# A change to a kernel

A Trainium2 kernel in raw Bass. Each change is traced through the code before it is run; then its result is given, and at the end why.

## The inputs

From the reference program:

~~~python
D_MODEL = 1024
BATCH = 1
SEQ = 128
DEPTH = 2
DEC_BATCH = 1
DEC_SEQ = 128
PAST_LEN = 128
GRID_W = 64
GLA_HEADS = 4
GLA_DK = 64
GLA_DV = 128
GLA_KEY = GLA_HEADS * GLA_DK
GLA_VAL = GLA_HEADS * GLA_DV
GLA_GATE_RANK = 16
GLA_GATE_NORM = 16.0
GLA_CHUNK = 64
CONV_CH = 256
CONV_WIDTH = 31
NA_HEADS = 4
NA_HD = 64
NA_DIM = NA_HEADS * NA_HD
NA_WIN_ROWS = 8
NA_WIN_COLS = 16
NA_QBLOCK = 16
NA_KBLOCK = NA_QBLOCK + NA_WIN_COLS
MIX_WIDTH = GLA_VAL + CONV_CH + NA_DIM
IN_SPLITS = (GLA_KEY, GLA_KEY, GLA_VAL, GLA_VAL, 2 * GLA_GATE_RANK, 2 * CONV_CH, NA_DIM, NA_DIM, NA_DIM)
IN_WIDTH = 2 * GLA_KEY + 2 * GLA_VAL + 2 * GLA_GATE_RANK + 2 * CONV_CH + 3 * NA_DIM
N_EXPERTS = 64
TOP_K = 8
N_GROUPS = 8
TOPK_GROUPS = 4
EXPERT_DIM = 256
SHARED_DIM = 256
ROUTED_SCALE = 2.5
MOE_BLOCK = 128
EPS = 1e-6
kernel_name = 'hybrid_gla_conv_natten_moe_diffusion_step'
~~~

The reference program's inputs, by name, type and shape:

~~~text
x_prompt: float32 [1, 128, 1024]
x_sample: float32 [1, 128, 1024]
state_gla: float32 [1, 2, 2, 4, 64, 128]
cache_na_k: float32 [1, 2, 4, 128, 64]
cache_na_v: float32 [1, 2, 4, 128, 64]
c: float32 [1, 1024]
c_ctx: float32 [1024]
w_ada: float32 [2, 1024, 6144]
b_ada: float32 [2, 6144]
norm_mix: float32 [2, 1024]
norm_ffn: float32 [2, 1024]
w_in: float32 [2, 1024, 2848]
gla_w_gate: float32 [2, 2, 16, 256]
gla_b_gate: float32 [2, 2, 256]
gla_out_norm: float32 [2, 128]
conv_dw: float32 [2, 31, 256]
conv_dw_b: float32 [2, 256]
conv_ln_g: float32 [2, 256]
conv_ln_b: float32 [2, 256]
conv_pw: float32 [2, 256, 256]
na_q_norm: float32 [2, 64]
na_k_norm: float32 [2, 64]
na_rpb: float32 [2, 4, 15, 31]
w_out: float32 [2, 1024, 1024]
router_w: float32 [2, 1024, 64]
router_bias: float32 [2, 64]
exp_w_gate: float32 [2, 64, 1024, 256]
exp_w_up: float32 [2, 64, 1024, 256]
exp_w_down: float32 [2, 64, 256, 1024]
sh_w_gate: float32 [2, 1024, 256]
sh_w_up: float32 [2, 1024, 256]
sh_w_down: float32 [2, 256, 1024]
~~~

## The kernel

This version passes the check below. Parts that the changes do not touch are left out, as marked.

~~~python
import concourse.bass as bass
from concourse import mybir
F32 = mybir.dt.float32
BF16 = mybir.dt.bfloat16
ALU = mybir.AluOpType
ACT = mybir.ActivationFunctionType
AX = mybir.AxisListType
P = 128
D = 1024
KT = D // P
DEPTH = 2
STREAMS = 2
HEADS = 4
DK = 64
DV = 128
PAIRS = HEADS // 2
RANK = 16
CONV_CH = 256
TAPS = 31
HALO = TAPS // 2
GRID_W = 64
WIN_ROWS = 8
WIN_COLS = 16
RPB_COLS = 2 * WIN_COLS - 1
RPB_HEAD = (2 * WIN_ROWS - 1) * RPB_COLS
IN_WIDTH = 2848
EXPERTS = 64
GROUPS = 8
PER_GROUP = EXPERTS // GROUPS
TOP_K = 8
TOP_GROUPS = 4
FF = 256
ROUTED_SCALE = 2.5
EPS = 1e-6
LEVELS = 7
NEVER = -1e30
SLOTS = 4
SLOT = 3 * KT * FF
ADA_CHUNKS = 12
ADA_FIRST = 4
IN_CHUNKS = [(1536, 544), (0, 512), (512, 512), (2080, 768), (1024, 512)]
OUT_CHUNKS = 2
PRE_SLOTS = 3
C_ADA = len(IN_CHUNKS)
C_OUT = C_ADA + ADA_CHUNKS
C_SH = C_OUT + OUT_CHUNKS
PRE = C_SH + 1
ADA_LATER = ADA_CHUNKS - ADA_FIRST
ADA_EARLY = 5
ADA_GLA = 9
UNITS_IN = [(0, 0, 2 * RANK, True, None)] + [(0, 2 * RANK + P * j, P, True, None) for j in range(4)]
UNITS_IN += [(1, P * j, P, True, None) for j in range(4)]
UNITS_IN += [(2, 0, 512, False, st) for st in range(STREAMS)]
UNITS_IN += [(3, c0, w, False, st) for st in range(STREAMS) for c0, w in ((0, 512), (512, 256))]
UNITS_IN += [(4, 0, 512, False, st) for st in range(STREAMS)]
LAST_UNIT = [max(u for u, unit in enumerate(UNITS_IN) if unit[0] == c) for c in range(len(IN_CHUNKS))]
PROJ_BANKS = (2, 3, 6, 7)
STORES = 4
TILE = 32
WIDTHS = [(4,), (1, 1, 1, 1), (2, 2), (3, 1), (2, 2), (1, 1, 1, 1), (3, 1), (2, 2), (2, 2), (1, 1, 1, 1),
          (3, 1), (2, 2), (2, 2), (1, 1, 1, 1), (3, 1), (2, 2), (2, 2), (3, 1), (1, 1, 1, 1), (2, 2), (3, 1),
          (2, 1, 1), (2, 2), (3, 1), (2, 2), (1, 1, 1, 1)]
PASSES = len(WIDTHS)
WIDE = [sum(ws.count(w) for ws in WIDTHS) for w in range(5)]
def placed():
    at = {w: sum(WIDE[w + 1:]) for w in range(1, 5)}
    experts = []
    for ws in WIDTHS:
        first = 0
        experts.append([])
        for w in ws:
            experts[-1].append((at[w], first, w))
            at[w] += 1
            first += w
    return experts
PLACED = placed()
LOADED = [(p, r) for p, experts in enumerate(PLACED) for r, first, w in experts]
EXPERT_PASS = [p for p, r in LOADED]
assert sorted(r for p, r in LOADED) == list(range(EXPERTS)) and all(sum(ws) == P // TILE for ws in WIDTHS)
LEFT_ROUNDS = 2
R_DW, R_DWB, R_LNG, R_LNB, R_ON, R_QN, R_KN, R_END = 0, 31, 32, 33, 34, 35, 36, 37
SIGNALS = """x_loaded c_loaded const_set const_step matrices c_sig c_step first_in0 first_in1
first_in2 first_in3 first_done first_kept first_bias bias_next small_in vec_in norm_in attn_in shared_in chunk_in0 chunk_in1 chunk_in2
gate_in0 gate_in1 gate_in2 gate_in3 down_in0 down_in1 down_in2 down_in3 act_step dve_step ada_done ada_kept bias_in square_done var_ready
root_ready mod_shown h_ready hT_shown hT_ready vec_shown vec_ready proj_done proj_kept z_shown la_log la_ready
conv_sig tap conv_ready convT_shown ctok_ready convB_shown conv_neg cact_ready pw_shown cat_conv nq_ready
kco_ready nT_shown nT_ready bias_ready scores_shown max_ready p_exp p_ready pT_shown pT_ready pv_shown cat_na
gg_sig decay_shown E_ready X_ready pair_shown masked att_ready o_shown go_ready goT_shown cat_gla st_pre
st_exp kd_ready st_shown st_kept mix_shown x_mid logits_shown scored g2_shown g2_kept stored y_out hs1 hs2 hs3 ordered tables_shown
tables_kept sorted_shown order_ready
rest1 rest2 chosen_ready counted places sh_gu sh_silu sh_act sh_turned sh_kept sh_done G_ready
S_ready X_shown X_kept gu_done silu_done act_done turned turn_kept Y_shown Y_kept scattered left_in left_base left_hot left_G left_Xs
left_Xk left_gu left_silu left_act left_turned left_kept left_Ys left_Yk left_done""".split()
def rpb_window(rpb, layer, head, half):
    flat = rpb.rearrange("l h r c -> l (h r c)")
    first = head * RPB_HEAD + (WIN_ROWS - 2 + half) * RPB_COLS + (WIN_COLS - 1) - (GRID_W - 1)
    row = flat[layer, first:first + 1]
    ap = [list(d) for d in row.ap]
    return bass.AP(row.tensor, row.offset, [[1, GRID_W], [RPB_COLS, 2], [1, GRID_W]])
def expert_slot(e):
    return (e + 2) % SLOTS
def build(nc, A):
    def sb(name, shape, dt=F32):
        return nc.alloc_sbuf_tensor(name, shape, dt)
    s = {name: nc.alloc_semaphore(name) for name in SIGNALS}
    ring = sb("ring", [P, SLOTS, SLOT])
    x = sb("x", [P, STREAMS, D])
    ada = sb("ada", [P, ADA_CHUNKS, P])
    h = sb("h", [P, STREAMS, D])
    gbc = sb("gbc", [P, D])
    hT = sb("hT", [P, KT, STREAMS * P])
    mid = sb("mid", [P, 5120])
    qT = mid[:, 0:512].rearrange("p (a n) -> p a n", a=PAIRS)
    kT = mid[:, 512:1024].rearrange("p (a n) -> p a n", a=PAIRS)
    v = mid[:, 1024:2048].rearrange("p (s n) -> p s n", s=STREAMS)
    gg = mid[:, 2048:3072].rearrange("p (s n) -> p s n", s=STREAMS)
    la = mid[:, 3072:4096].rearrange("p (s a n) -> p s a n", s=STREAMS, a=2)
    ci = mid[:, 4096:5120].rearrange("p (a n) -> p a n", a=4)
    lrT = sb("lrT", [33, STREAMS * P])
    nax = sb("nax", [P, STREAMS, 3 * HEADS * DK])
    cat = sb("cat", [P, KT, STREAMS * P])
    sm = sb("sm", [P, 256])
    ident = sb("ident", [P, P])
    flip = sb("flip", [P, P])
    pick = sb("pick", [P, 4, STREAMS, P])
    mf = sb("mf", [P, LEVELS + 1, P])
    mb = sb("mb", [P, LEVELS + 1, P])
    suf = sb("suf", [P, 2, P])
    maskf = sb("maskf", [P, LEVELS + 1, P], BF16)
    maskb = sb("maskb", [P, LEVELS, P], BF16)
    maskr = sb("maskr", [P, P])
    tri8 = sb("tri8", [P, GROUPS, GROUPS])
    zero = sb("zero", [P, P])
    cs = sb("cs", [P, KT, 32])
    craw = sb("craw", [P, 3, 2, KT])
    vec = sb("vec", [R_END, CONV_CH])
    vecT = sb("vecT", [P, 2, R_END])
    wg = sb("wg", [33, 2 * HEADS * DK])
    s0 = sb("s0", [P, 2, HEADS, DV])
    gk = sb("gk", [P, DK])
    wpw = sb("wpw", [P, 2, CONV_CH])
    wr = sb("wr", [P, KT, EXPERTS])
    rbias = sb("rbias", [P, EXPERTS])
    hpad = sb("hpad", [P, 2, STREAMS, P + 2 * HALO])
    gate = sb("gate", [P, STREAMS, EXPERTS])
    ones = sb("ones", [P, P])
    wanted = sb("wanted", [P, LEFT_ROUNDS * P])
    caps = sb("caps", [P, EXPERTS])
    expert_no = sb("expert_no", [P, EXPERTS])
    class Scratch:
        def __init__(self, base):
            self.base, self.at = base, 0
        def take(self, n):
            self.at += n
            return self.base[:, self.at - n:self.at]
# ... lines 156 to 174 left out
    E = h[:, :, :].rearrange("p s (l n) -> p s l n", n=P)
    X = hT[:, :, :].rearrange("p k n -> p (k n)").rearrange("p (b l n) -> p b l n", b=2, n=P)
# ... lines 177 to 188 left out
    Y = hTf[:, 0:D]
    tmf = tm[:].rearrange("p l n -> p (l n)")
    G = [tmf[:, 128 * b:128 * (b + 1)].bitcast(BF16).rearrange("p (s n) -> p s n", s=STREAMS)
         for b in range(2)]
    S = tmf[:, 384:640].rearrange("p (s n) -> p s n", s=STREAMS)
# ... lines 194 to 196 left out
    biased = naf[:, 128:256].rearrange("p (s n) -> p s n", s=2)
    chosen = naf[:, 256:384].rearrange("p (s n) -> p s n", s=2)
    top = naf[:, 384:512].rearrange("p (s g n) -> p s g n", s=2, n=8)
    ties = naf[:, 1092:1220].rearrange("p (s g n) -> p s g n", s=2, n=8)
    beats = naf[:, 1220:1348].rearrange("p (s g n) -> p s g n", s=2, n=8)
    grp = naf[:, 640:656].rearrange("p (s g) -> p s g", s=2)
    place = naf[:, 700:828].rearrange("p (s e) -> p s e", s=2)
    load = naf[0:EXPERTS, 836:900]
    left_i = naf[0:EXPERTS, 900:964].bitcast(mybir.dt.int32)
    any_left = naf[0:EXPERTS, 692:693]
    any_left_i = naf[0:EXPERTS, 693:694].bitcast(mybir.dt.int32)
    own_load = naf[0:EXPERTS, 1092:1156]
    own_key = naf[0:EXPERTS, 1156:1220]
    keys = naf[0:EXPERTS, 1220:1284]
    order = naf[0:EXPERTS, 1284:1348]
    order_i = naf[0:EXPERTS, 1348:1412].bitcast(mybir.dt.int32)
    load_rank = naf[0:EXPERTS, 1412:1413]
    sel = naf[:, 964:1092].rearrange("p (s e) -> p s e", s=2)
    rank, best = (naf[:, at:at + 16].rearrange("p (s n) -> p s n", s=2) for at in (656, 672))
    tot = naf[:, 688:690]
    ps = nc.alloc_psum_tensor("ps", [P, 8, 512], F32)
    def bank(b, lo=0, hi=512):
        return ps[:, b, lo:hi]
    const_steps = [0]
    def step(ins):
        const_steps[0] += 1
        ins.then_inc(s["const_step"], 1)
    def steps_done(eng):
        eng.wait_ge(s["const_step"], const_steps[0])
    def keep(view, cond, fill, base, pattern, mult):
        step(nc.gpsimd.affine_select(out=view, in_=view, compare_op=cond, fill=fill, base=base,
                                     pattern=pattern, channel_multiplier=mult))
    def number(view, pattern, base=0, mult=0):
        step(nc.gpsimd.iota(view, pattern, base=base, channel_multiplier=mult,
                            allow_small_or_imprecise_dtypes=True))
    def halves(lv):
        w = P >> (lv + 1)
        return ([t[:, lv, :].rearrange("p (b a r) -> p b a r", a=2, r=w)[:, :, a, :]
                 for t in (mf, mb, maskf, maskb)] for a in range(2))
    def ada_product(w, out):
        for kt in range(KT):
            for c in range(4):
                last = nc.tensor.matmul(out[32 * c:32 * (c + 1), :], cs[:, kt, :], w[:, kt, P * c:P * (c + 1)],
                                        start=(kt == 0), stop=(kt == KT - 1))
        return last
    def ada_weights(slot):
        return ring[:, slot, 0:KT * 512].rearrange("p (k n) -> p k n", k=KT)
    def ada_columns(which, n):
        return A["w_ada"][which, :, 512 * n:512 * (n + 1)].rearrange("(p k) n -> p k n", k=KT)
    def load_bias(eng, which, lo, hi, sem):
        for c in range(4):
            eng.dma_start(ada[32 * c + 2:32 * c + 3, lo:hi, :],
                          A["b_ada"][bass.ds(which, 1), :].rearrange("l (n c m) -> l n c m", c=4, m=P)[:, lo:hi, c, :])\
               .then_inc(sem, 16)
    CONSTANTS = ((cs, 0.0), (ident, 0.0), (flip, 0.0), (pick, 0.0), (mf, 1.0), (mb, 1.0), (suf, 1.0), (maskf, 1.0),
                 (maskb, 1.0), (maskr, 0.0), (tri8, 1.0), (zero, 0.0), (s0, 0.0), (wg, 0.0), (lrT, 1.0), (hpad, 0.0),
                 (ones, 1.0)) + tuple(
                     (caps[:, sum(WIDE[w + 1:]):sum(WIDE[w:])], float(TILE * w)) for w in range(1, 5))
    first_in = [s["first_in0"], s["first_in1"], s["first_in2"], s["first_in3"]]
    with nc.Block() as block:
        @block.gpsimd
        def _(pool):
            number(wanted[:], [[1, LEFT_ROUNDS * P]])
            number(expert_no[:], [[0, EXPERTS]], mult=1)
            pool.wait_ge(s["const_set"], len(CONSTANTS))
            keep(ident[:], ALU.not_equal, 1.0, 0, [[-1, P]], 1)
            keep(flip[:], ALU.not_equal, 1.0, -(P - 1), [[1, P]], 1)
            for c in range(4):
                for st in range(STREAMS):
                    keep(pick[:, c, st, :], ALU.not_equal, 1.0, -(32 * c + st), [[0, P]], 1)
            keep(mf[:, LEVELS, :], ALU.is_ge, 0.0, 0, [[1, P]], -1)
            keep(mb[:, LEVELS, :], ALU.is_ge, 0.0, 0, [[-1, P]], 1)
            keep(suf[:, 0, :], ALU.is_ge, 0.0, -1, [[-1, P]], 1)
            keep(suf[:, 1, :], ALU.is_ge, 0.0, -1, [[1, P]], -1)
            step(nc.gpsimd.memset(maskf[:, LEVELS, :], 0.0))
            rows = [maskr[64 * half:64 * half + 64, :].rearrange("p (r k) -> p r k", k=GRID_W) for half in range(2)]
            for half in range(2):
                steps_done(pool)
                keep(rows[half][:, :, 0:48], ALU.is_ge, NEVER, -(GRID_W - 1 - 8), [[0, 2], [1, 48]], 1)
            steps_done(pool)
            keep(tri8[:], ALU.is_ge, 0.0, -1, [[1, GROUPS], [-1, GROUPS]], 0)
            steps_done(pool)
            for c in range(4):
                for st in range(STREAMS):
                    keep(pick[:, c, st, :], ALU.not_equal, 1.0, -(32 * c + 2), [[0, P]], 1)
            keep(maskf[:, LEVELS, :], ALU.not_equal, 2.0, 0, [[-1, P]], 1)
            for half in range(2):
                steps_done(pool)
                keep(rows[half][:, :, 16:64], ALU.is_ge, NEVER, GRID_W - 1 + 7 - 16, [[0, 2], [-1, 48]], -1)
            steps_done(pool)
        @block.sync
        def _(sp):
            sp.dma_start(craw[:, 0, 0, :], A["c_ctx"].rearrange("(p k) -> p k", k=KT)).then_inc(s["c_loaded"], 16)
            sp.dma_start(craw[:, 0, 1, :], A["c"][0].rearrange("(p k) -> p k", k=KT)).then_inc(s["c_loaded"], 16)
            for n in range(ADA_FIRST):
                sp.dma_start(ada_weights(n), ada_columns(0, n)).then_inc(first_in[n], 16)
            for st, name in ((0, "x_prompt"), (1, "x_sample")):
                sp.dma_start(x[:, st, :], A[name][0]).then_inc(s["x_loaded"], 16)
            sp.wait_ge(s["x_loaded"], 32)
        @block.tensor
        def _(pe):
            pe.wait_ge(s["c_step"], 1)
            for n in range(ADA_FIRST):
                pe.wait_ge(first_in[n], 16)
                ada_product(ada_weights(n), ps[:, n, 0:P]).then_inc(s["first_done"], 1)
        @block.scalar
        def _(act):
            act.wait_ge(s["c_loaded"], 32)
            nc.scalar.activation(craw[:, 1], craw[:, 0], ACT.Sigmoid).then_inc(s["c_sig"], 1)
            for n in range(ADA_FIRST):
                act.wait_ge(s["first_done"], n + 1)
                nc.scalar.copy(ada[:, n, :], ps[:, n, 0:P]).then_inc(s["first_kept"], 1)
            act.wait_ge(s["first_kept"], ADA_FIRST)
            load_bias(act, 0, 0, ADA_FIRST, s["first_bias"])
            act.wait_ge(s["first_bias"], 64)
        @block.vector
        def _(dve):
            for t, val in CONSTANTS:
                nc.vector.memset(t[:], val).then_inc(s["const_set"], 1)
            dve.wait_ge(s["c_sig"], 1)
            dve.wait_ge(s["const_set"], 1)
            nc.vector.tensor_tensor(cs[:, :, 0:2].rearrange("p k s -> p s k"), craw[:, 0], craw[:, 1],
                                    ALU.mult).then_inc(s["c_step"], 1)
    def dma_in(eng, out, in_, sem):
        eng.dma_start(out, in_).then_inc(sem, 16)
    def pre_slot(n):
        return n % PRE_SLOTS
    def pre_loaded(eng, n):
        eng.wait_ge(chunk_in[pre_slot(n)], 16 * (n // PRE_SLOTS + 1))
    def load_gate_up(eng, slot, weights, sem):
        for j, w in enumerate(weights):
            dma_in(eng, slot[:, KT * FF * j:KT * FF * (j + 1)].rearrange("p (k n) -> p k n", k=KT),
                   w.rearrange("(p k) n -> p k n", k=KT), sem)
    def load_down(eng, slot, w, sem):
        dma_in(eng, slot[:, 2 * KT * FF:SLOT].rearrange("p (j n) -> p j n", j=2),
               w.rearrange("(p j) n -> p j n", j=2), sem)
    def gate_up(slot, k):
        return slot[:, 0:2 * KT * FF].rearrange("p (a k n) -> p a k n", a=2, k=KT)[:, :, k, :]
    def down(slot, j, half):
        return slot[:, 2 * KT * FF:SLOT].rearrange("p (j n) -> p j n", j=2)[:, j, 512 * half:512 * (half + 1)]
    def chunk_used(eng, n):
        if n < C_ADA:
            eng.wait_ge(s["proj_done"], LAST_UNIT[n] + 1)
        elif n < C_OUT:
            eng.wait_ge(s["ada_done"], n - C_ADA + 1)
        elif n < C_SH:
            eng.wait_ge(s["mix_shown"], 2 * (n - C_OUT + 1))
        else:
            eng.wait_ge(s["sh_done"], STREAMS)
# ... lines 346 to 348 left out
    N_SMALL, N_VEC, N_ATTN = 18, 8, 2 * HEADS + 2
# ... lines 350 to 352 left out
    with nc.Block() as block:
# ... lines 354 to 411 left out
            def gate_up_free(k):
                slot = expert_slot(k)
                if k >= SLOTS:
                    sp.wait_ge(s["gu_done"], EXPERT_PASS[k - SLOTS] + 1)
                elif slot < PRE_SLOTS:
                    chunk_used(sp, max(n for n in range(PRE) if pre_slot(n) == slot))
                else:
                    sp.wait_ge(s["st_kept"], 1)
                    sp.wait_ge(s["go_ready"], STREAMS)
                    sp.wait_ge(s["stored"], 16 * STORES * (layer + 1))
# ... lines 422 to 436 left out
        def rsqrt_dve(dve, link, k, ss, v, r0, t, r, scale):
            nc.vector.tensor_scalar(v, ss, scale, EPS, ALU.mult, ALU.add).then_inc(s["var_ready"], 1)
            dve.wait_ge(s["root_ready"], k + 1)
            link(nc.vector.tensor_tensor(t, r0, r0, ALU.mult))
            link(nc.vector.tensor_tensor(t, t, v, ALU.mult))
            link(nc.vector.tensor_scalar(t, t, -0.5, 1.5, ALU.mult, ALU.add))
            link(nc.vector.tensor_tensor(r, r0, t, ALU.mult))
        def rsqrt_act(act, link, k, v, r0):
            act.wait_ge(s["var_ready"], k + 1)
            link(nc.scalar.activation(r0, v, ACT.Ln))
            nc.scalar.activation(r0, r0, ACT.Exp, scale=-0.5).then_inc(s["root_ready"], 1)
        def numbers(k, part):
            at, n = ((0, 2), (20, 16), (10, 2), (100, 4), (120, 4), (140, 2))[k]
            return sm[:, at + n * part:at + n * (part + 1)]
        N_IN, N_QK, N_CONV, N_GLA, N_FFN = 0, 1, 2, 3, 5
# ... lines 452 to 470 left out
        def ada_bank(m):
            return bank(m % 2 if m < ADA_EARLY else 4 + m % 2 if m < ADA_GLA else 5, 0, P)
        @block.tensor
        def _(pe):
            mm = nc.tensor.matmul
            def show(n, st, b):
                for c in range(4):
                    last = mm(bank(b, P * c, P * (c + 1)), pick[:, c, st, :], ada[:, n, :], start=True, stop=True)
                return last
            def modulation(k):
                for st in range(STREAMS):
                    for half in range(2):
                        show(6 * k + 2 + half, st, 4 * st + half)
                    for half in range(2):
                        last = show(6 * k + half, st, 4 * st + 2 + half)
                    last.then_inc(s["mod_shown"], 1)
            def turn_h(k):
                for st in range(STREAMS):
                    pe.wait_ge(s["h_ready"], STREAMS * k + st + 1)
                    ht = h[:, st, :].rearrange("t (p k) -> t k p", k=KT)
                    for kt in range(KT):
                        last = nc.tensor.transpose(bank(4 * st + kt // 4, P * (kt % 4), P * (kt % 4 + 1)),
                                                   ht[:, kt, :], ident[:])
                    last.then_inc(s["hT_shown"], 1)
            def ada_step(m):
                pre_loaded(pe, C_ADA + m)
                if m == 0:
                    pe.wait_ge(s["la_ready"], STREAMS)
                elif m == ADA_EARLY + 1:
                    pe.wait_ge(s["cat_conv"], 1)
                elif m > ADA_GLA:
                    pe.wait_ge(s["ada_kept"], m)
                elif m != ADA_EARLY and m > 1:
                    pe.wait_ge(s["ada_kept"], m - 1)
                ada_product(ada_weights(pre_slot(C_ADA + m)), ada_bank(m)).then_inc(s["ada_done"], 1)
# ... lines 506 to 609 left out
            def decays(g):
                st, a, dr = g // 4, g // 2 % 2, g % 2
                if g:
                    pe.wait_ge(s["E_ready"], g)
                m = (mf, mb)[dr]
                for b in range(2):
                    last = mm(bank(b), la[:, st, dr, P * a:P * (a + 1)],
                              m[:, 4 * b:4 * (b + 1), :].rearrange("p l n -> p (l n)"), start=True, stop=True)
                last.then_inc(s["decay_shown"], 1)
# ... lines 619 to 672 left out
            def mix(half, st, tiles):
                w = ada_weights(pre_slot(C_OUT + half))
                for kt in tiles:
                    last = mm(bank(PROJ_BANKS[2 * half + st]), cat[:, kt, P * st:P * (st + 1)], w[:, kt, :],
                              start=(kt == HEADS), stop=(kt == HEADS - 1))
                return last
# ... lines 679 to 744 left out
            def gather(X_bank, onehot, half):
                for k in range(KT // 2):
                    for st in range(STREAMS):
                        for part in range(3):
                            last = mm(bank(X_bank, P * k, P * (k + 1)), hs[:, part, st, KT // 2 * half + k, :],
                                      onehot[:, st],
                                      start=(st == 0 and part == 0), stop=(st == STREAMS - 1 and part == 2))
                return last
            def tiles(p):
                k0 = EXPERT_PASS.index(p)
                return [(TILE * (first + i), expert_slot(k0 + c))
                        for c, (r, first, w) in enumerate(PLACED[p]) for i in range(w)]
            def gate_up_pass(b, tiles):
                for kt in range(KT):
                    for first, slot in tiles:
                        last = mm(ps[first:first + TILE, 4, :], X_e[:, b, kt, first:first + TILE],
                                  gate_up(ring[:, slot, :], kt), start=(kt == 0), stop=(kt == KT - 1))
                return last
            def turn_weights():
                for st in range(STREAMS):
                    nc.tensor.transpose(bank(5, FF + P * st, FF + P * (st + 1)),
                                        S[:, st], ident[:])
            def turn_acts():
                a_in = acts[:, 0, :].rearrange("t (p j) -> t j p", j=2)
                for j in range(2):
                    last = nc.tensor.transpose(bank(5, P * j, P * (j + 1)), a_in[:, j, :], ident[:])
                return last
            def down_pass(tiles, half):
                for j in range(2):
                    for first, slot in tiles:
                        last = mm(ps[first:first + TILE, 7, :], turn[:, P * j + first:P * j + first + TILE],
                                  down(ring[:, slot, :], j, half), start=(j == 0), stop=(j == 1))
                return last
            def scatter():
                for st in range(STREAMS):
                    for half in range(2):
                        last = mm(bank(2 * st + half), turn[:, FF + P * st:FF + P * (st + 1)],
                                  Y[:, 512 * half:512 * (half + 1)], start=False, stop=False, skip_group_check=True)
                return last
# ... lines 784 to 799 left out
                                  start=False, stop=False, skip_group_check=True)
                last.then_inc(s["sh_done"], 1)
            for p in range(PASSES):
                q = p % 2
                used = [EXPERT_PASS.index(p) + c for c in range(len(PLACED[p]))]
                for k in used:
                    pe.wait_ge(gate_in[expert_slot(k)], 32 * (k // SLOTS + 1))
                pe.wait_ge(s["X_kept"], 2 * p + 2)
                gate_up_pass(q, tiles(p)).then_inc(s["gu_done"], 1)
                if p:
                    pe.wait_ge(s["Y_kept"], 2 * p)
                    scatter().then_inc(s["scattered"], 1)
                pe.wait_ge(s["S_ready"], p + 1)
                turn_weights()
                pe.wait_ge(s["act_done"], p + 1)
                turn_acts().then_inc(s["turned"], 1)
                if p + 1 < PASSES:
                    pe.wait_ge(s["G_ready"], p + 2)
                    gather(6, G[1 - q], 0).then_inc(s["X_shown"], 1)
                for k in used:
                    pe.wait_ge(down_in[expert_slot(k)], 16 * (k // SLOTS + 1))
                pe.wait_ge(s["turn_kept"], p + 1)
                down_pass(tiles(p), 0).then_inc(s["Y_shown"], 1)
                if p + 1 < PASSES:
                    pe.wait_ge(s["X_kept"], 2 * p + 3)
                    gather(6, G[1 - q], 1).then_inc(s["X_shown"], 1)
                pe.wait_ge(s["Y_kept"], 2 * p + 1)
                down_pass(tiles(p), 1).then_inc(s["Y_shown"], 1)
            pe.wait_ge(s["Y_kept"], 2 * PASSES)
            scatter().then_inc(s["scattered"], 1)
            left_any = pe.value_load(any_left_i[0:1, 0:1], min_val=0, max_val=STREAMS * P)
            with pe.If(left_any > 0):
                pe.wait_ge(s["scattered"], PASSES)
                pe.sem_inc(s["left_done"], 1)
                left_tiles = [(TILE * i, 0) for i in range(P // TILE)]
                with pe.Fori(0, EXPERTS) as k:
                    tokens = pe.value_load(left_i[0:1, bass.ds(k, 1)], min_val=0, max_val=STREAMS * P)
                    for r in range(LEFT_ROUNDS):
                        m = k * LEFT_ROUNDS + r + 1
                        with pe.If(tokens > P * r):
                            pe.wait_ge(s["left_G"], m)
                            gather(6, G[0], 0).then_inc(s["left_Xs"], 1)
                            turn_weights()
                            pe.wait_ge(s["left_Xk"], m * 2 - 1)
                            gather(6, G[0], 1).then_inc(s["left_Xs"], 1)
                            pe.wait_ge(s["left_Xk"], m * 2)
                            pe.wait_ge(s["left_in"], k * 48 + 48)
                            gate_up_pass(0, left_tiles).then_inc(s["left_gu"], 1)
                            pe.wait_ge(s["left_act"], m)
                            turn_acts().then_inc(s["left_turned"], 1)
                            pe.wait_ge(s["left_kept"], m)
                            down_pass(left_tiles, 0).then_inc(s["left_Ys"], 1)
                            pe.wait_ge(s["left_Yk"], m * 2 - 1)
                            down_pass(left_tiles, 1).then_inc(s["left_Ys"], 1)
                            pe.wait_ge(s["left_Yk"], m * 2)
                            scatter().then_inc(s["left_done"], 1)
                            pe.wait_ge(s["left_done"], m + 1)
                        with pe.Else():
                            for name, n in (("left_Xs", 2), ("left_gu", 1), ("left_turned", 1), ("left_Ys", 2),
                                            ("left_done", 1)):
                                pe.sem_inc(s[name], n)
        @block.scalar
        def _(act):
            count = [0]
            def link(ins):
                count[0] += 1
                ins.then_inc(s["act_step"], 1)
                act.wait_ge(s["act_step"], count[0])
            def two(b):
                return ps[:, b:b + 2, :].rearrange("p b n -> p (b n)")
            def squares(k):
                for st in range(STREAMS):
                    if k == N_FFN:
                        act.wait_ge(s["x_mid"], 3 + st)
                    last = nc.scalar.activation(h[:, st, :], x[:, st, :], ACT.Square,
                                                accum_out=numbers(k, 0)[:, st:st + 1])
                last.then_inc(s["square_done"], 1)
            def keep_hT(k):
                for st in range(STREAMS):
                    act.wait_ge(s["hT_shown"], STREAMS * k + st + 1)
                    nc.scalar.copy(hT[:, :, P * st:P * (st + 1)], two(4 * st).rearrange("p (k n) -> p k n", n=P))\
                      .then_inc(s["hT_ready"], 1)
            squares(0)
            rsqrt_act(act, link, N_IN, numbers(N_IN, 1), numbers(N_IN, 2))
            def keep_ada(m):
                act.wait_ge(s["ada_done"], m + 1)
                nc.scalar.copy(ada[:, (ADA_FIRST + m) % ADA_CHUNKS, :], ada_bank(m)).then_inc(s["ada_kept"], 1)
            keep_hT(0)
            for u, (c, c0, w, by_channel, st) in enumerate(UNITS_IN):
                act.wait_ge(s["proj_done"], u + 1)
                b = PROJ_BANKS[u % len(PROJ_BANKS)]
                wide = bank(b, 0, STREAMS * P)
                if u == 0:
                    last = nc.scalar.copy(lrT[0:2 * RANK, :], ps[0:2 * RANK, b, 0:STREAMS * P])
                elif c == 0:
                    last = nc.scalar.copy(ci[:, u - 1, :], wide)
                elif c == 1 and u < 7:
                    last = nc.scalar.mul(qT[:, u - 5, :], wide, float(DK) ** -0.5)
                elif c == 1:
                    last = nc.scalar.copy(kT[:, u - 7, :], wide)
                else:
                    last = nc.scalar.copy(((v, nax, gg)[c - 2])[:, st, c0:c0 + w], bank(b, 0, w))
                last.then_inc(s["proj_kept"], 1)
                if u == LAST_UNIT[3]:
                    rsqrt_act(act, link, N_QK, numbers(N_QK, 1), numbers(N_QK, 2))
                if u == 3:
                    act.wait_ge(s["vec_shown"], 1)
                    nc.scalar.copy(vecT[:], bank(5, 0, 2 * 64).rearrange("p (c r) -> p c r", c=2)[:, :, 0:R_END])\
                      .then_inc(s["vec_ready"], 1)
                if u == 4:
                    for st2 in range(STREAMS):
                        act.wait_ge(s["z_shown"], st2 + 1)
                        z = la[:, st2, :, :].rearrange("p a n -> p (a n)")
                        link(nc.scalar.activation(z, bank(st2), ACT.Abs))
                        link(nc.scalar.activation(z, z, ACT.Exp, scale=-1.0))
# ... lines 915 to 996 left out
                last = nc.scalar.copy(g2[:, st, :], two(4 * st))
            last.then_inc(s["g2_kept"], 1)
            for part, left, done in ((1, "rest1", "hs2"), (2, "rest2", "hs3")):
                for st in range(STREAMS):
                    act.wait_ge(s[left], st + 1)
                    nc.scalar.copy(hs[:, part, st], h[:, st, :].rearrange("t (n k) -> t k n", k=KT))\
                      .then_inc(s[done], 1)
            for st in range(STREAMS):
                if st == 1:
                    act.wait_ge(s["tables_shown"], 1)
                    nc.scalar.copy(tables, ps[0:EXPERTS, 6, :].rearrange("p (a n) -> p a n", a=4))\
                      .then_inc(s["tables_kept"], 1)
                act.wait_ge(s["sh_gu"], st + 1)
                nc.scalar.activation(silu[:, st, :], bank(4 + st, 0, FF), ACT.Silu).then_inc(s["sh_silu"], 1)
            def keep_X(b, half):
                return nc.scalar.copy(X_e[:, b, KT // 2 * half:KT // 2 * (half + 1), :],
                                      bank(6).rearrange("p (k n) -> p k n", n=P))
            act.wait_ge(s["X_shown"], 1)
            keep_X(0, 0).then_inc(s["X_kept"], 1)
            for st in range(STREAMS):
                act.wait_ge(s["sh_turned"], st + 1)
                nc.scalar.copy(sh_actT[:, st, :], bank(4 + st, 0, FF)).then_inc(s["sh_kept"], 1)
            act.wait_ge(s["X_shown"], 2)
            keep_X(0, 1).then_inc(s["X_kept"], 1)
            act.wait_ge(s["sh_done"], STREAMS)
            act.wait_ge(s["places"], 1)
            for p in range(PASSES):
                act.wait_ge(s["gu_done"], p + 1)
                act.wait_ge(s["sh_act"], STREAMS)
                nc.scalar.activation(silu[:, 0, :], bank(4, 0, FF), ACT.Silu).then_inc(s["silu_done"], 1)
                act.wait_ge(s["turned"], p + 1)
                nc.scalar.copy(turn, bank(5)).then_inc(s["turn_kept"], 1)
                if p + 1 < PASSES:
                    for half in range(2):
                        act.wait_ge(s["X_shown"], 2 * p + 3 + half)
                        keep_X(1 - p % 2, half).then_inc(s["X_kept"], 1)
            left_any = act.value_load(any_left_i[0:1, 0:1], min_val=0, max_val=STREAMS * P)
            with act.If(left_any > 0):
                with act.Fori(0, EXPERTS) as k:
                    tokens = act.value_load(left_i[0:1, bass.ds(k, 1)], min_val=0, max_val=STREAMS * P)
                    for r in range(LEFT_ROUNDS):
                        m = k * LEFT_ROUNDS + r + 1
                        with act.If(tokens > P * r):
                            act.wait_ge(s["left_done"], m)
                            if r == 0:
                                e = act.value_load(order_i[0:1, bass.ds(k, 1)], min_val=0, max_val=EXPERTS - 1)
                                load_gate_up(act, ring[:, 0, :],
                                             [A[w][layer, bass.ds(e, 1)][0] for w in ("exp_w_gate", "exp_w_up")],
                                             s["left_in"])
                                load_down(act, ring[:, 0, :], A["exp_w_down"][layer, bass.ds(e, 1)][0], s["left_in"])
                            for half in range(2):
                                act.wait_ge(s["left_Xs"], m * 2 - 1 + half)
                                keep_X(0, half).then_inc(s["left_Xk"], 1)
                            act.wait_ge(s["left_gu"], m)
                            nc.scalar.activation(silu[:, 0, :], bank(4, 0, FF), ACT.Silu).then_inc(s["left_silu"], 1)
                            act.wait_ge(s["left_turned"], m)
                            nc.scalar.copy(turn, bank(5)).then_inc(s["left_kept"], 1)
                        with act.Else():
                            for name, n in (("left_Xk", 2), ("left_silu", 1), ("left_kept", 1)):
                                act.sem_inc(s[name], n)
                            if r == 0:
                                act.sem_inc(s["left_in"], 48)
        @block.vector
        def _(dve):
            count = [0]
            def link(ins):
                count[0] += 1
                ins.then_inc(s["dve_step"], 1)
                dve.wait_ge(s["dve_step"], count[0])
            tt, ts, stt = nc.vector.tensor_tensor, nc.vector.tensor_scalar, nc.vector.scalar_tensor_tensor
            def two(b):
                return ps[:, b:b + 2, :].rearrange("p b n -> p (b n)")
            tmflat = tm[:].rearrange("p l n -> p (l n)")
            def modulate(k, norm):
                dve.wait_ge(s["square_done"], k + 1)
                rsqrt_dve(dve, link, norm, *[numbers(norm, j) for j in range(5)], 1.0 / D)
                dve.wait_ge(s["norm_in"], 16 * (k + 1))
                for st in range(STREAMS):
                    dve.wait_ge(s["mod_shown"], STREAMS * k + st + 1)
                    link(stt(out=tmflat, in0=two(4 * st), scalar=1.0, in1=gbc[:], op0=ALU.add, op1=ALU.mult))
                    link(stt(out=h[:, st, :], in0=x[:, st, :], scalar=numbers(norm, 4)[:, st:st + 1], in1=tmflat,
                             op0=ALU.mult, op1=ALU.mult))
                    tt(h[:, st, :], h[:, st, :], two(4 * st + 2), ALU.add).then_inc(s["h_ready"], 1)
            modulate(0, N_IN)
            for st in range(STREAMS):
                dve.wait_ge(s["la_log"], st + 1)
                z = la[:, st, :, :].rearrange("p a n -> p (a n)")
                link(stt(out=z, in0=bank(st), scalar=0.0, in1=z, op0=ALU.min, op1=ALU.subtract))
                ts(z, z, 1.0 / 16.0, None, ALU.mult).then_inc(s["la_ready"], 1)
            dve.wait_ge(s["conv_sig"], 1)
            for c in range(2):
                link(tt(hpad[:, c, :, HALO:HALO + P], ci[:, c, :].rearrange("p (s t) -> p s t", s=2),
                        csig[:, c, :].rearrange("p (s t) -> p s t", s=2), ALU.mult))
            dve.wait_ge(s["vec_ready"], 1)
            for t in range(TAPS):
                for c in range(2):
                    k = 2 * t + c
                    shifted = hpad[:, c, :, t:t + P]
                    wt = vecT[:, c, R_DW + t:R_DW + t + 1]
                    if t == 0:
                        ins = ts(cacc[:, c, :, :], shifted, wt, vecT[:, c, R_DWB:R_DWB + 1], ALU.mult, ALU.add)
                    else:
                        dve.wait_ge(s["tap"], k - 1)
                        ins = stt(out=cacc[:, c, :, :], in0=shifted, scalar=wt, in1=cacc[:, c, :, :],
                                  op0=ALU.mult, op1=ALU.add)
                    ins.then_inc(s["tap"], 1)
            dve.wait_ge(s["tap"], 2 * TAPS)
            nc.vector.memset(sm[:, 176:177], 0.0).then_inc(s["conv_ready"], 1)
            dve.wait_ge(s["proj_kept"], LAST_UNIT[3] + 1)
            dve.wait_ge(s["hT_ready"], STREAMS)
            link(tt(sq, nax[:, :, 0:512], nax[:, :, 0:512], ALU.mult))
            link(nc.vector.tensor_reduce(numbers(N_QK, 0), sq.rearrange("p s (g d) -> p (s g) d", d=DK), AX.X, ALU.add))
            rsqrt_dve(dve, link, N_QK, *[numbers(N_QK, j) for j in range(5)], 1.0 / DK)
            r = numbers(N_QK, 4)
            link(ts(r.rearrange("p (s g) -> p s g", s=2)[:, :, 0:HEADS], r.rearrange("p (s g) -> p s g", s=2)[:, :, 0:HEADS],
                    float(DK) ** -0.5, None, ALU.mult))
            for st in range(STREAMS):
                last = tt(nq[:, st, :].rearrange("p (g d) -> p g d", d=DK),
# ... lines 1115 to 1238 left out
            link(nc.vector.tensor_copy(own_load, ps[0:EXPERTS, 2, 192:192 + EXPERTS]))
            link(stt(out=own_key, in0=own_load, scalar=-float(EXPERTS), in1=expert_no[0:EXPERTS, :], op0=ALU.mult,
                     op1=ALU.add))
            link(ts(keys, ps[0:EXPERTS, 2, 128:128 + EXPERTS], -float(EXPERTS), None, ALU.mult))
            link(tt(keys, keys, wanted[0:EXPERTS, 0:EXPERTS], ALU.add))
            link(tt(keys, own_key, keys, ALU.is_gt))
# ... lines 1245 to 1248 left out
            link(nc.vector.tensor_copy(load, ps[0:EXPERTS, 7, 320:320 + EXPERTS]))
            link(tt(load, load, caps[0:EXPERTS, :], ALU.subtract))
            link(ts(load, load, 0.0, None, ALU.max))
            nc.vector.tensor_copy(left_i, load)
# ... lines 1253 to 1257 left out
            def runs(p):
                out = []
                for r, first, w in PLACED[p]:
                    if out and out[-1][0] + out[-1][3] == r and out[-1][2] == w:
                        out[-1][3] += 1
                    else:
                        out.append([r, first, w, 1])
                return [(r, TILE * first, TILE * w, n) for r, first, w, n in out]
            def spread(t, r, cap, n):
                return t[:, :, r:r + n].unsqueeze(3).broadcast_to([P, STREAMS, n, cap])
            def onehot(out, p):
                for r, first, cap, n in runs(p):
                    last = tt(out[:, :, first:first + n * cap].rearrange("p s (n c) -> p s n c", n=n),
                              wanted[:, 0:cap].unsqueeze(1).unsqueeze(1).broadcast_to([P, STREAMS, n, cap]),
                              spread(place, r, cap, n), ALU.is_equal)
                return last
            def weigh(hot, p):
                for r, first, cap, n in runs(p):
                    last = tt(S[:, :, first:first + n * cap].rearrange("p s (n c) -> p s n c", n=n),
                              hot[:, :, first:first + n * cap].rearrange("p s (n c) -> p s n c", n=n),
                              spread(gate, r, cap, n), ALU.mult)
                return last
            dve.wait_ge(s["places"], 1)
            onehot(G[0], 0).then_inc(s["G_ready"], 1)
            onehot(G[1], 1).then_inc(s["G_ready"], 1)
            dve.wait_ge(s["G_ready"], 1)
            weigh(G[0], 0).then_inc(s["S_ready"], 1)
            for st in range(STREAMS):
                dve.wait_ge(s["sh_silu"], st + 1)
                tt(acts[:, st, :], silu[:, st, :], bank(4 + st, FF, 2 * FF), ALU.mult).then_inc(s["sh_act"], 1)
            dve.wait_ge(s["sh_turned"], STREAMS)
            for p in range(PASSES):
                dve.wait_ge(s["silu_done"], p + 1)
                tt(acts[:, 0, :], silu[:, 0, :], bank(4, FF, 2 * FF), ALU.mult).then_inc(s["act_done"], 1)
                dve.wait_ge(s["Y_shown"], 2 * p + 1)
                nc.vector.tensor_copy(Y[:, 0:512], bank(7)).then_inc(s["Y_kept"], 1)
                if p + 1 < PASSES:
                    dve.wait_ge(s["G_ready"], p + 2)
                    weigh(G[(p + 1) % 2], p + 1).then_inc(s["S_ready"], 1)
                if p + 2 < PASSES:
                    dve.wait_ge(s["S_ready"], p + 1)
                    onehot(G[p % 2], p + 2).then_inc(s["G_ready"], 1)
                dve.wait_ge(s["Y_shown"], 2 * p + 2)
                nc.vector.tensor_copy(Y[:, 512:1024], bank(7)).then_inc(s["Y_kept"], 1)
            left_any = dve.value_load(any_left_i[0:1, 0:1], min_val=0, max_val=STREAMS * P)
            with dve.If(left_any > 0):
                tt(place, place, caps[:].unsqueeze(1).broadcast_to([P, STREAMS, EXPERTS]), ALU.subtract)\
                  .then_inc(s["left_base"], 1)
                dve.wait_ge(s["left_base"], 1)
                with dve.Fori(0, EXPERTS) as k:
                    tokens = dve.value_load(left_i[0:1, bass.ds(k, 1)], min_val=0, max_val=STREAMS * P)
                    for r in range(LEFT_ROUNDS):
                        m = k * LEFT_ROUNDS + r + 1
                        with dve.If(tokens > P * r):
                            dve.wait_ge(s["left_done"], m)
                            tt(G[0], wanted[:, P * r:P * (r + 1)].unsqueeze(1).broadcast_to([P, STREAMS, P]),
                               place[:, :, bass.ds(k, 1)].broadcast_to([P, STREAMS, P]), ALU.is_equal)\
                              .then_inc(s["left_hot"], 1)
                            dve.wait_ge(s["left_hot"], m)
                            tt(S, G[0], gate[:, :, bass.ds(k, 1)].broadcast_to([P, STREAMS, P]), ALU.mult)\
                              .then_inc(s["left_G"], 1)
                            dve.wait_ge(s["left_silu"], m)
                            tt(acts[:, 0, :], silu[:, 0, :], bank(4, FF, 2 * FF), ALU.mult).then_inc(s["left_act"], 1)
                            for half in range(2):
                                dve.wait_ge(s["left_Ys"], m * 2 - 1 + half)
                                nc.vector.tensor_copy(Y[:, 512 * half:512 * (half + 1)], bank(7))\
                                  .then_inc(s["left_Yk"], 1)
                        with dve.Else():
                            for name, n in (("left_hot", 1), ("left_G", 1), ("left_act", 1), ("left_Yk", 2)):
                                dve.sem_inc(s[name], n)
                dve.wait_ge(s["left_done"], LEFT_ROUNDS * EXPERTS + 1)
            dve.wait_ge(s["scattered"], PASSES)
            for st in range(STREAMS):
                link(tt(tmflat, two(2 * st), g2[:, st, :], ALU.mult))
                link(tt(x[:, st, :], x[:, st, :], tmflat, ALU.add))
        @block.gpsimd
        def _(pool):
            with pool.If(layer < 1):
                for lv in range(LEVELS):
                    w = P >> (lv + 1)
                    nb = P // (2 * w)
                    early, late = halves(lv)
                    blocks = [[-2 * w, nb], [0, w]]
                    keep(late[0], ALU.is_ge, 0.0, -w, blocks, 1)
                    keep(early[0], ALU.is_ge, 0.0, -1, [[-2 * w, nb], [-1, w]], 1)
                    keep(early[1], ALU.is_ge, 0.0, 0, [[-2 * w, nb], [-1, w]], 1)
                    keep(late[1], ALU.is_ge, 0.0, -w, blocks, 1)
                    keep(late[2], ALU.is_ge, 0.0, 0, blocks, 1)
                    step(nc.gpsimd.memset(early[2], 0.0))
                    keep(early[3], ALU.is_ge, 0.0, -w, blocks, 1)
                    step(nc.gpsimd.memset(late[3], 0.0))
                steps_done(pool)
                for lv in range(LEVELS):
                    w = P >> (lv + 1)
                    nb = P // (2 * w)
                    early, late = halves(lv)
                    blocks_up = [[2 * w, nb], [0, w]]
                    tok_up = [[2 * w, nb], [1, w]]
                    keep(late[0], ALU.is_ge, 0.0, w, tok_up, -1)
                    keep(early[0], ALU.is_ge, 0.0, w - 1, blocks_up, -1)
                    keep(early[1], ALU.is_ge, 0.0, w - 1, blocks_up, -1)
                    keep(late[1], ALU.is_ge, 0.0, w - 1, tok_up, -1)
                    keep(late[2], ALU.is_ge, 0.0, w - 1, blocks_up, -1)
                    keep(early[3], ALU.is_ge, 0.0, 2 * w - 1, blocks_up, -1)
                steps_done(pool)
                pool.sem_inc(s["matrices"], 1)
            with pool.Else():
                pool.sem_inc(s["matrices"], 1)
            pool.wait_ge(s["attn_in"], 16 * N_ATTN)
            nc.gpsimd.tensor_tensor(biasr, biasr, maskr[:].unsqueeze(1).broadcast_to([P, HEADS, P]), ALU.add)\
              .then_inc(s["bias_ready"], 1)
            pool.wait_ge(s["small_in"], 16 * N_SMALL)
            pool.wait_ge(s["nq_ready"], 1)
            nc.gpsimd.tensor_tensor(kco.rearrange("p (h d) -> p h d", h=HEADS),
                                    nq[:, 0, 256:512].rearrange("p (h d) -> p h d", h=HEADS),
                                    gk[:].unsqueeze(1).broadcast_to([P, HEADS, DK]), ALU.mult).then_inc(s["kco_ready"], 1)
            pool.wait_ge(s["kco_ready"], 1)
            dma_in(pool, A["new_cache_na_k"][0, layer].rearrange("h t d -> t h d"),
                   kco.rearrange("p (h d) -> p h d", h=HEADS), s["stored"])
            dma_in(pool, A["new_cache_na_v"][0, layer].rearrange("h t d -> t h d"),
                   nax[:, 0, 512:768].rearrange("p (h d) -> p h d", h=HEADS), s["stored"])
            pool.wait_ge(s["pv_shown"], 1)
            pool.wait_ge(s["X_ready"], 1)
            for g in range(1, 8):
                decayed(pool, nc.gpsimd.tensor_tensor, g)
# ... lines 1383 to 1396 left out
        def _(pool):
            for name in SIGNALS:
                if name not in ("stored", "const_step", "x_loaded", "c_sig", "c_step", "y_out", "c_loaded", "const_set",
                                "first_in0", "first_in1", "first_in2", "first_in3", "first_done", "first_kept",
                                "first_bias"):
                    pool.sem_clear(s[name])
# ... lines 1403 to 1405 left out
        def _(sp):
            sp.dma_start(A["y_prompt"][0], x[:, 0, :]).then_inc(s["y_out"], 16)
            sp.dma_start(A["y_sample"][0], x[:, 1, :]).then_inc(s["y_out"], 16)
            sp.wait_ge(s["y_out"], 32)
_INS = ["x_prompt", "x_sample", "state_gla", "cache_na_k", "cache_na_v", "c", "c_ctx", "w_ada", "b_ada", "norm_mix",
# ... lines 1411 to 1413 left out
_OUTS = [("y_prompt", (1, 128, 1024)), ("y_sample", (1, 128, 1024)), ("new_state_gla", (1, 2, 2, 4, 64, 128)),
         ("new_cache_na_k", (1, 2, 4, 128, 64)), ("new_cache_na_v", (1, 2, 4, 128, 64))]
def kernel(**inputs):
# ... lines 1417 to 1421 left out
    for name in _INS:
        a = _np.ascontiguousarray(inputs[name])
        arrays[f"in_{name}"] = a
        tensors[name] = nc.dram_tensor(f"in_{name}", a.shape, F32, kind="ExternalInput").ap()
    for name, shape in _OUTS:
        tensors[name] = nc.dram_tensor(f"out_{name}", shape, F32, kind="ExternalOutput").ap()
# ... lines 1428 to 1431 left out
~~~

## The check

Each version is built for the chip and then run in the instruction-level simulator with its race detector on. The run must end, and the outputs must be finite and agree with the reference within bounds. A version can fail by a data race, a semaphore race, a deadlock, NaN or inf, wrong values, a read of memory that it has not written, or a refusal by the build. The simulator fills memory that was never written with NaN and refuses most reads of bytes that still belong to an earlier tile.

## Change 1, to the kernel above

~~~diff
--- before.py
+++ after.py
@@ -57,9 +57,7 @@
 PROJ_BANKS = (2, 3, 6, 7)
 STORES = 4
 TILE = 32
-WIDTHS = [(4,), (1, 1, 1, 1), (2, 2), (3, 1), (2, 2), (1, 1, 1, 1), (3, 1), (2, 2), (2, 2), (1, 1, 1, 1),
-          (3, 1), (2, 2), (2, 2), (1, 1, 1, 1), (3, 1), (2, 2), (2, 2), (3, 1), (1, 1, 1, 1), (2, 2), (3, 1),
-          (2, 1, 1), (2, 2), (3, 1), (2, 2), (1, 1, 1, 1)]
+WIDTHS = [(3, 1), (2, 2), (1, 1, 1, 1)] * 8
 PASSES = len(WIDTHS)
 WIDE = [sum(ws.count(w) for ws in WIDTHS) for w in range(5)]
 def placed():
@@ -251,7 +249,7 @@
     CONSTANTS = ((cs, 0.0), (ident, 0.0), (flip, 0.0), (pick, 0.0), (mf, 1.0), (mb, 1.0), (suf, 1.0), (maskf, 1.0),
                  (maskb, 1.0), (maskr, 0.0), (tri8, 1.0), (zero, 0.0), (s0, 0.0), (wg, 0.0), (lrT, 1.0), (hpad, 0.0),
                  (ones, 1.0)) + tuple(
-                     (caps[:, sum(WIDE[w + 1:]):sum(WIDE[w:])], float(TILE * w)) for w in range(1, 5))
+                     (caps[:, sum(WIDE[w + 1:]):sum(WIDE[w:])], float(TILE * w)) for w in range(1, 5) if WIDE[w])
     first_in = [s["first_in0"], s["first_in1"], s["first_in2"], s["first_in3"]]
     with nc.Block() as block:
         @block.gpsimd
~~~

### Trace

1. Hunk 1 replaces `WIDTHS` by `[(3, 1), (2, 2), (1, 1, 1, 1)] * 8`. It alters `PASSES`, `WIDE`, `PLACED`, `LOADED`, `EXPERT_PASS`, the ring slots per pass, the counts of `gu_done`, `X_kept`, `Y_kept`, `S_ready`, `G_ready`, `scattered`, and the values in `caps`.
Hunk 2 drops entries of `CONSTANTS` with `WIDE[w] == 0`; it touches the `caps` memsets and the count of `const_set`.

2. Counts. `PASSES` = 24 (was 26). Width 1: (1+4)·8 = 40; width 2: 16; width 3: 8; width 4: 0. The sum is 64 and every pass sums to 4 = `P // TILE`. `at` = {4: 0, 3: 0, 2: 8, 1: 24}, so ranks 0..63 each occur once and the module `assert` holds.

3. `caps`. w=1: columns 24:64 = 32; w=2: 8:24 = 64; w=3: 0:8 = 96; w=4 would be 0:0 and is filtered. All 64 columns are written. `CONSTANTS` has 17+3 = 20 entries; `pool.wait_ge(s["const_set"], len(CONSTANTS))` follows that number.

4. Ring slots. Pass 0: k=0,1, slots 2,3. Pass 1: k=2,3, slots 0,1. Pass 2: k=4..7, slots 2,3,0,1. Pass 3: k=8,9. Pass 23: k=60..63. Can a load wait on its own pass? `gate_up_free(k)` waits `gu_done >= EXPERT_PASS[k-4] + 1`. k=4 needs 1, k=6 needs 2, k=8..11 need 3, k=63 needs `EXPERT_PASS[59]+1` = 23. No pass holds more than four experts, so k−4 is always an earlier pass. `gate_in` counts `32 * (k // SLOTS + 1)` depend on k alone. New: k=1 (slot 3) is needed in pass 0; its waits `st_kept`, `go_ready`, `stored` come from the mixer phase, before pass 0. The sync queue's load order and the down-slot wait are in lines 422 to 436, left out.

5. `runs(p)`. Pass 0: (0,0,3),(24,3,1) gives columns 0:96 and 96:128. Pass 1: ranks 8,9 merge, n=2, cap 64. Pass 2: ranks 25..28, n=4, cap 32. Pass 23: ranks 60..63. All 128 columns of `G` and `S` are written, and `r + n` ≤ 64.

6. Capacity. The tokens select 256·8 = 2048 places, mean 32 per expert. Old caps by rank: 128, 7×96, 23×64, 33×32, total 3328. New: 8×96, 16×64, 40×32, total 3072. Rank 0 falls 128→96 and ranks 24..30 fall 64→32. The old table gives 64 to 31 ranks, which suggests that about that many experts hold more than 32 tokens on these inputs. With 24 ranks above 32, `load - caps` is very likely positive somewhere, and `If(left_any > 0)` is entered. The old version probably skipped it, so that branch needs tracing.

7. Leftover round, slot 0. With m = 2k+r+1, PE waits `scattered >= PASSES`, then sets `left_done` to 1. ACT waits `left_done >= m` before loading `ring[:, 0, :]`; at m=1 all pass reads of slot 0 precede the last `scatter`. Three DMAs give 48; PE waits `left_in >= k*48+48`. Can ACT's `Else` increments run ahead and meet that wait? A later k's increment is issued after ACT's waits on `left_gu` and `left_turned` of round m, which follow PE's wait. Closed by `act.wait_ge(s["left_gu"], m)`.

8. Skipped rounds. In an `Else`, PE adds 1 to `left_done` only after `pe.wait_ge(s["left_done"], m + 1)` of the previous active round, so the values rise in one order. ACT's `left_Xk` += 2 comes after its wait on `left_turned`; its last `copy(turn, bank(5)).then_inc(left_kept)` may still be in flight when `act.sem_inc(left_kept, 1)` of the next skipped round is issued. The Trainium skill, "PSUM — Partial Sum Buffer", states that a sequencer-only instruction waits for dispatch of earlier instructions, not completion. So for active m followed by skipped m+1, `left_kept` can reach m through the bare increment before `turn` is written, and PE's `wait_ge(left_kept, m)` releases `down_pass` early.

9. Does that sequence arise? A leftover is below 128 tokens, so r=0 is active and r=1 skipped for every such expert: it follows directly. ACT has no wait between the copy and `sem_inc`; only the `If(tokens > P)` branch lies between. DVE has the same shape: `tensor_copy(Y[:, 512:1024], bank(7)).then_inc(left_Yk)` then `dve.sem_inc(left_Yk, 2)`, which meets PE's `left_Yk >= 2m` ahead of `scatter` reading `Y`. No printed line orders these increments.

10. Banks in the round: `turn_weights` writes bank 5 after `left_G`, gather bank 6 is guarded by `left_Xk`, bank 4 by `left_act` of the previous round. The `tensor_copy(left_i, load)` carries no increment; its ordering lies in lines 1253 to 1257, left out.

11. The static passes close in steps 2 to 5. The fault of steps 8 and 9 depends on leftovers existing and on the old version having skipped the branch; step 6 makes both likely but not certain. The wait met by two different increments comes before the stale read of `turn`. Forecast: a semaphore race on `left_kept` or `left_Yk`.

Verdict before the run: it fails with a semaphore race (chance of passing: 40 in 100).

### Result

The version failed with a semaphore race.

~~~text
SemaphoreRace: PE (I-5962) waits for semaphore $238 left_kept >= 1, which can be met by Activation (I-6679) (incremented it to 1) and also by Activation (I-6708) (incremented it to 2): on hardware the wait may pass after either.
~~~

## Trying a fix

Steps 8 and 9 found this: I-6679 is likely ACT's `turn` copy, count 1, and I-6708 its skipped-round `sem_inc`, count 2, against PE's `left_kept >= 1`. DVE's `left_Yk` has the same slip. Both engines need round m's `left_done` first.

~~~diff
--- before.py
+++ after.py
@@ -1050,4 +1050,5 @@
                             act.wait_ge(s["left_turned"], m)
                             nc.scalar.copy(turn, bank(5)).then_inc(s["left_kept"], 1)
+                            act.wait_ge(s["left_done"], m + 1)
                         with act.Else():
                             for name, n in (("left_Xk", 2), ("left_silu", 1), ("left_kept", 1)):
@@ -1321,4 +1322,5 @@
                                 nc.vector.tensor_copy(Y[:, 512 * half:512 * (half + 1)], bank(7))\
                                   .then_inc(s["left_Yk"], 1)
+                            dve.wait_ge(s["left_done"], m + 1)
                         with dve.Else():
                             for name, n in (("left_hot", 1), ("left_G", 1), ("left_act", 1), ("left_Yk", 2)):
~~~

`scatter` raises `left_done` to m+1 only after PE's waits on `left_kept` and `left_Yk`, so every skipped-round increment now follows those waits. PE's next bare increment of `left_done` follows its own wait for m+1, so the new waits are safe too. Nothing that `scatter` needs follows them, so no deadlock. The other leftover counts already have such an order. The remaining risk is a hidden fault in left-out lines or in the newly entered branch. Chance of passing: 83 in 100.

The patched version passed the check.

The run confirms that the two waits end the reported race; it was not run on a chip. The DVE hunk was not tested alone, so it is not proven. "Both engines need round m's `left_done` first" is too strong: each engine waiting on its own `left_kept` or `left_Yk` would order the increments. The patch gives up bare increments running ahead of `scatter`; active rounds already wait on `left_done`.

## Why change 1 failed

An increment beyond a wait's count that could also meet the wait in a counted one's place is safe only when it is ordered after the wait or after the increments counted; by the Trainium skill, "PSUM — Partial Sum Buffer", for a bare `sem_inc` behind a compute instruction's `then_inc` dispatch order supplies neither. The passing kernel likely skipped the leftover branch, which protected these lines. A bare increment landing first could release `down_pass` onto a partly written `turn`, so a chip could give wrong values (not run).

The trace in hindsight. Steps 8 and 9 decided it, with the right cause. Step 6 is false once: "The old table gives 64 to 31 ranks". The old widths give 1+7 = 8 ranks above width 2 and then 23, so only ranks 8..30 held 64, and 31 ranks held at least 64; the slip does not change what the step concludes. Step 6 guessed the loads; the message settles that the branch runs with leftovers at `k = 0`. Step 9's "below 128 tokens" was also a guess. Steps 4 and 10 rested on left-out lines. The `left_Yk` race was not reported; the patched version orders it too.

To carry over. When a capacity table changes, check whether a dormant overflow branch now runs, and trace it. There, a bare `sem_inc` in a skipped round needs a wait or an explicit drain that proves the previous round's `then_inc` on the same semaphore has landed or been consumed.
